# A change to a kernel

A Trainium2 kernel in raw Bass. Each change is traced through the code before it is run; then its result is given, and at the end why.

## The inputs

From the reference program:

~~~python
D_MODEL = 1024
BATCH = 1
SEQ = 256
DEPTH = 2
D_FF = 2816
EPS = 1e-6
Q_BLOCK = 128
NEG_INF = -1e30
MLA_HEADS = 8
MLA_NOPE_DIM = 64
MLA_ROPE_DIM = 32
MLA_V_DIM = 64
MLA_Q_RANK = 256
MLA_KV_RANK = 128
ROPE_BASE = 10000.0
DIFF_HEADS = 8
DIFF_HEAD_DIM = 32
POOL_WINDOWS = (2, 4, 8, 16)
POOL_GROUP = 128
POOL_WIDTH = POOL_GROUP * len(POOL_WINDOWS)
N_BRANCH = 3
BRANCH_WIDTH = 512
DIFF_QK = DIFF_HEADS * 2 * DIFF_HEAD_DIM
DIFF_V = DIFF_HEADS * 2 * DIFF_HEAD_DIM
GATE_WIDTH = N_BRANCH * D_MODEL
IN_SPLITS = (MLA_Q_RANK, MLA_KV_RANK, MLA_ROPE_DIM, DIFF_QK, DIFF_QK, DIFF_V, POOL_WIDTH, GATE_WIDTH)
IN_WIDTH = sum(IN_SPLITS)
SB_HEADS = 8
SB_HEAD_DIM = D_MODEL // SB_HEADS
SB_WIDTH = SB_HEADS * SB_HEAD_DIM
SB_BLOCK = 128
S5_WIDTH = D_MODEL // 2
S5_GROUP = 16
S5_GROUPS = S5_WIDTH // S5_GROUP
S5_STATE = 64
S5_DT_MIN = 1e-3
S5_DT_MAX = 1e-1
EVEN_IN = 4 * SB_WIDTH + 2 * S5_WIDTH
EVEN_MIX = SB_WIDTH + S5_WIDTH
GLA_HEADS = 4
GLA_KEY = D_MODEL // 2
def setup_inputs(seed=0):
    out = dict(first_inputs(seed))
    for name, value in second_inputs(seed + 1).items():
        if name != "x":
            out[name + "_2"] = value
    return out
def setup_inputs(seed=0):
    import zlib
    import numpy as np
    out = dict(_drawn_inputs(seed))
    spreads = {}
    factors = {'ffn1_norm': 3.031,
     'mla_q_norm': 8.0,
     'mla_kv_norm': 8.0,
     'pool_b': 5.53,
     'sb_q_norm_g_2': 8.0,
     'sb_k_norm_g_2': 8.0,
     's5_lambda_re_2': 64.0,
     's5_lambda_im_2': 32.856,
     's5_log_dt_2': 35.016,
     's5_b_re_2': 45.296,
     's5_b_im_2': 46.92,
     's5_c_re_2': 46.624,
     's5_c_im_2': 46.128,
     's5_b_glu_2': 25.773,
     'gla_o_norm_g_2': 17.35}
    for name, (base, spread) in spreads.items():
        noise = np.random.default_rng([zlib.crc32(name.encode()), seed]).standard_normal(out[name].shape)
        drawn = base * np.exp(spread * noise) if base else spread * noise
        out[name] = __import__('jax').numpy.asarray(drawn.astype(out[name].dtype))
    for name, factor in factors.items():
        out[name] = (out[name] * factor).astype(out[name].dtype)
    return out
~~~

## The kernel

This version passes the check below. Parts that the changes do not touch are left out, as marked.

~~~python
from contextlib import ExitStack
from itertools import accumulate
import numpy as np
import concourse.bass as bass
from concourse import mybir
ALU = mybir.AluOpType
ACT = mybir.ActivationFunctionType
AX = mybir.AxisListType
F32 = mybir.dt.float32
F32R = mybir.dt.float32r
I32 = mybir.dt.int32
P = 128
SEQ = 256
D = 1024
DT = D // P
# ... lines 16 to 19 left out
SLOT = 2048
# ... lines 21 to 25 left out
FC = 2 * P
FF_STEPS = D_FF // FC
HEADS = 8
NOPE, ROPE, VD = 64, 32, 64
QK = NOPE + ROPE
MLA_SCALE = QK ** -0.5
DH = 32
DIFF_SCALE = DH ** -0.5
# ... lines 34 to 36 left out
BR = 512
T_TRI, T_CAUSAL, T_STRICT, T_CHUNK = 0, 128, 512, 640
T_SEG, T_CNT, T_INVF, T_SIGN = 768, 1024, 1088, 1089
T_TIME, T_IDENT, T_WIDTH = 1090, 1346, 1474
V_N1, V_NM, V_N2, V_QN, V_KVN, V_SUB = 0, 8, 16, 24, 26, 27
# ... lines 42 to 44 left out
S_CQ, S_CKV, S_DQ, S_UQ, S_UKV, S_DK, S_DV, S_POOL, S_GATE = 0, 1, 2, 4, 5, 6, 8, 10, 12
S_BRANCH, S_OUT, MIX_SLOTS = 24, 30, 34
# ... lines 47 to 66 stand in the diff
TABLE_STEPS = (7, 8, 9)
TABLE_SLOTS = [3 * s + 2 for s in TABLE_STEPS]
LINE, ROOM = 8, 128
def below(rows):
    return (LINE - rows // 4) % ROOM
THREE, SQUARE, FULL, ENTRY = -64, 64, 0, 32
# ... lines 73 to 79 stand in the diff
ODD_AT = [below(FULL if G_V <= n < G_OUT else THREE) for n in range(ODD_SLOTS)]
FIRST_AT, APART_AT, LAST_AT = ffn_at((3, 6)), ffn_at(()), ffn_at(TABLE_SLOTS + [TABLE_SLOTS[1] + 1])
AT = (FIRST_AT + MIX_AT + APART_AT + (APART_AT + MIX_AT + APART_AT) * (DEPTH - 2) + APART_AT + MIX_AT + LAST_AT
# ... lines 83 to 87 left out
    def __init__(self, sem, base=0):
        self.sem, self.base = sem, base
    def __call__(self, count):
        return self.sem, self.base + count
class Core:
    def __init__(self, nc, ctx, weights):
# ... lines 94 to 100 left out
        self.tab = sb("table", [P, T_WIDTH])
        self.constants = sb("constants", [P, 2])
        self.eps, self.quarter = self.constants[:, 0:1], self.constants[:, 1:2]
        self.wh = sb("w_high", [P, RING, SLOT + ROOM], F32R)
        self.wl = sb("w_low", [P, RING, SLOT + ROOM], F32R)
        self.rstd = sb("rstd", [P, SEQ + 2])
        self.h = sb("resid", [P, DT, SEQ])
        self.x = sb("x", [P, 2, DT, SEQ], F32R)
        self.xh, self.xl = self.x[:, 0], self.x[:, 1]
        with ExitStack() as inner:
            self.parts = inner.enter_context(nc.sbuf_tensor("sum_parts", [P, 2, SEQ], F32R))
# ... lines 112 to 115 left out
        self.ones = sb("ones", [P, 5, P])
# ... lines 117 to 119 left out
        self.ps = ctx.enter_context(nc.psum_tensor("ps", [P, 8, 512], F32))
        self.landed = [self.sem(f"landed{j}") for j in range(RING)]
        self.hi_made, self.lo_made, self.done = self.sem("hi_made"), self.sem("lo_made"), self.sem("bank_filled")
# ... lines 123 to 128 left out
        self.narrow = {}
# ... lines 130 to 133 left out
    def bank(self, b, width=512):
        return self.ps[:, b, 0:width]
    def halves(self, b):
        return self.ps[:, b, :].rearrange("p (a t) -> p a t", a=2)
# ... lines 138 to 159 left out
    def scale(self, n):
        return self.rstd[:, 0:SEQ].unsqueeze(1).to_broadcast([P, n, SEQ])
    def scale_column(self, t):
        return self.rstd[:, SEQ + t:SEQ + t + 1]
    def made(self, n):
        return PAIR_PARTS if n < 2 else PAIR_PARTS + THIRD_PARTS + n - 2
# ... lines 166 to 179 left out
    def split_low(self, dve, n):
# ... lines 181 to 187 left out
        gained, gain, f = self.narrow[n]
# ... lines 189 to 194 left out
        return self.narrow[n][2] if n in self.narrow and self.narrow[n][2] else SIZES[n]
# ... lines 196 to 198 left out
    def weights_at(self, n, kt, width):
        return (self.slot(w, n)[:, 0:kt * width].rearrange("p (k n) -> p k n", k=kt) for w in (self.wh, self.wl))
def exact3(pe, out, ah, al, bh, bl, start, stop):
    pe.matmul(out, ah, bh, start=start, stop=False, skip_group_check=True)
    pe.matmul(out, ah, bl, start=False, stop=False, skip_group_check=True)
    return pe.matmul(out, al, bh, start=False, stop=stop, skip_group_check=True)
# ... lines 205 to 207 left out
def four_columns(pe, out, w, x):
    for half in range(2):
        for q in range(4):
            k = 4 * half + q
            mm = pe.matmul(out[QUAD * q:QUAD * q + QUAD, :], w[:, k, :], x[:, k, :], start=(half == 0), stop=(half == 1),
                           skip_group_check=True)
    return mm
# ... lines 215 to 217 left out
        for n, bank in enumerate(banks):
# ... lines 219 to 226 left out
def project(c, pe, bank, n, kt, norm=None, tokens=False, width=FC, copies=None, midway={}):
    wh, wl = c.weights_at(n, kt, width)
# ... lines 229 to 237 left out
        xh, xl = (c.xh, c.xl) if copies is None or k >= COPIED else (copies[:, 0], copies[:, 1])
# ... lines 239 to 249 left out
def values_half(c, pe, banks, n, half, between=None):
    wh, wl = c.weights_at(n, DT // 2, 2 * FC)
    pe.wait_ge(c.lo_made, c.made(n))
    for i, bank in enumerate(banks):
# ... lines 254 to 264 left out
B_SUM, COPIED = 3, 1
class Norm:
    def __init__(self, c, i, gain, fed, tokens=None, bank=B_SUM):
        self.c, self.gain, self.fed, self.spare, self.bank = c, gain, fed, c.rt, bank
        self.turned = None if tokens is None else Tally(c.column_made, tokens)
        self.x_high, self.x_low = (Tally(s, 4 * (i - 1) + PIECES) for s in (c.xh_made, c.xl_made))
        self.squared = Tally(c.sq_made, 4 * i)
        self.summed, self.averaged = Tally(c.sum_made, i), Tally(c.mean_made, i)
# ... lines 273 to 311 left out
    def mean(self, pe):
        self.average(pe).then_inc(self.c.mean_made, 1)
# ... lines 314 to 322 left out
    def columns(self, dve):
        c = self.c
        for t in range(2):
            f = slice(t * P, (t + 1) * P)
            ins = dve.tensor_tensor_reduce(self.spare[:, f], c.rstd[:, f], c.tab[:, T_IDENT:T_IDENT + P], 1.0, 0.0, ALU.mult,
                                           ALU.add, c.rstd[:, SEQ + t:SEQ + t + 1])
        ins.then_inc(c.column_made, 1)
# ... lines 330 to 346 left out
    def mean(self, pe):
        pe.wait_ge(self.share_made, 1)
        super().mean(pe)
# ... lines 350 to 363 left out
    def mean(self, pe):
        c, e = self.c, self.e
        pe.wait_ge(e.sum_made, 1)
        pe.matmul(c.bank(B_SUM + 1, SEQ), c.ones[:, 0, :], e.sq[:, 2, :], start=True, stop=True).then_inc(c.mean_made, 1)
# ... lines 368 to 378 left out
    def columns(self, dve):
        c, e = self.c, self.e
        for t in range(2):
            f = slice(t * P, (t + 1) * P)
            ins = dve.tensor_tensor_reduce(e.mix[:, f], e.mix[:, f], c.tab[:, T_IDENT:T_IDENT + P], 1.0, 0.0, ALU.mult,
                                           ALU.add, e.turn[:, t:t + 1])
        c.dve_link(ins)
        dve.scalar_tensor_tensor(out=e.turn[:, 2:4], in0=e.turn[:, 0:2], scalar=EPS, in1=e.turn[:, 0:2], op0=ALU.mult,
                                 op1=ALU.mult)
        dve.reciprocal(c.rstd[:, SEQ:SEQ + 2], e.turn[:, 0:2]).then_inc(c.column_made, 1)
# ... lines 389 to 406 left out
        self.c, self.b, self.base, self.units = c, b, base, units
        self.norm, self.next, self.before, self.aside = norm, following, before, aside
# ... lines 409 to 411 left out
        self.filled = Tally(c.done, units)
    def scalar(self, act):
        c, b, base = self.c, self.b, self.base
# ... lines 415 to 448 left out
        c, b, base = self.c, self.b, self.base
        scale = c.scale(2)
# ... lines 451 to 499 left out
        c, b, base = self.c, self.b, self.base
# ... lines 501 to 546 left out
        c, b, base = self.c, self.b, self.base
# ... lines 548 to 572 left out
        c, b, base = self.c, self.b, self.base
        scale = c.scale(2)
# ... lines 575 to 614 left out
        c, b, base = self.c, self.b, self.base
# ... lines 616 to 678 left out
    for part in PI_PARTS:
        ln(dve.scalar_tensor_tensor(out=ang, in0=turns, scalar=-part, in1=ang, op0=ALU.mult, op1=ALU.add))
    ln(dve.tensor_scalar(ang, ang, PI_LOW, -PI_LOW, ALU.min, ALU.max))
class Setup(Nothing):
    def __init__(self, c, ctx, x, first, table, pos, vectors):
        self.c, self.x, self.first, self.table, self.pos, self.vectors, self.norm = c, x, first, table, pos, vectors, None
# ... lines 685 to 689 left out
        self.rows, self.weights = self.room[:, :, 0, :], self.room[:, :, 1:3, :]
# ... lines 691 to 725 left out
    def sync(self, sp):
# ... lines 727 to 731 left out
        for b, s in enumerate((self.half_in, c.landed[2])):
            half = slice(b * SLOT // 2, (b + 1) * SLOT // 2)
# ... lines 734 to 820 left out
            act.activation(c.sin[:, :], self.ang[:, :], ACT.Sin).then_inc(self.sines_made, 1)
            act.activation(c.cos[:, :], self.turns[:, :], ACT.Sin).then_inc(self.sines_made, 1)
# ... lines 823 to 830 stand in the diff
         + [(n, 0, "resid") for n in range(S_OUT, MIX_SLOTS)])
def unit_of(n, part=0):
    return next(u for u, x in enumerate(UNITS) if x[:2] == (n, part))
FIRST_KV, FIRST_PAIRED, FIRST_BRANCH = unit_of(S_UKV), unit_of(S_DK), unit_of(S_BRANCH)
def unit_bank(u):
    if FIRST_KV <= u < FIRST_KV + 3:
        return B_S + 1 + u - FIRST_KV
    if u == FIRST_KV + 3:
# ... lines 839 to 855 stand in the diff
    merged_low=4, x_copied=1)
class MixerBuffers:
    def __init__(self, c, ctx):
        sb = lambda n, shape, dt=F32: ctx.enter_context(c.nc.sbuf_tensor(f"mix_{n}", shape, dt))
        self.arena = sb("arena", [P, 10, SEQ])
        self.kr = sb("k_rope", [P, SEQ])
        self.q, self.k, self.v = sb("q", [P, HEADS, SEQ]), sb("k", [P, HEADS, SEQ]), sb("v", [P, 2, HEADS * VD])
        self.dq, self.dk, self.dv = sb("dq", [P, 4, SEQ]), sb("dk", [P, 4, SEQ]), sb("dv", [P, 2, BR])
        self.pp = sb("pool_in", [P, 4, PAD + SEQ])
        self.sc, self.pr = sb("scores", [P, 2, 3 * P]), sb("probs", [P, 2, 3 * P])
        self.bias = sb("bias", [P, 2, 3 * P])
        self.pt = sb("probs_t", [P, 2, 3 * P])
        self.mx, self.nm, self.rs, self.rr = (sb(n, [P, 4]) for n in ("max", "neg_max", "row_sum", "inv_sum"))
# ... lines 869 to 876 left out
class Mixer:
    def __init__(self, c, m, l, base, units, norm, following):
# ... lines 879 to 886 stand in the diff
        return self.m.bias[:, 0, 0:QUAD]
    def half_spread(self):
        return self.m.bias[:, 1, 0:P]
    def diff_root(self):
        return self.m.arena[:, 0, :]
    def gate(self, b, i):
# ... lines 893 to 898 stand in the diff
        c, m, t = self.c, self.m, self.t
        flat = m.arena[:, :, :].rearrange("p a t -> p (a t)")
        pa, pb = (flat[:, i * 4 * (PAD + SEQ):(i + 1) * 4 * (PAD + SEQ)].rearrange("p (g t) -> p g t", g=4)
                  for i in range(2))
        pool.wait_ge(*self.norm.x_low(4))
# ... lines 904 to 910 stand in the diff
            pool.tensor_scalar(m.bias[:, h % 2, :], c.dist[:, :], -SLOPES[h] / DIFF_SCALE, None,
                               ALU.mult).then_inc(t["bias_made"].sem, 1)
        make_bias(0)
        make_bias(1)
        pool.wait_ge(*t["q_roped"](1))
# ... lines 916 to 918 left out
        pool.wait_ge(*t["read_d"](emptied(unit_of(S_POOL + 1))))
# ... lines 920 to 925 left out
        for h in range(2, HEADS):
            make_bias(h)
# ... lines 928 to 934 stand in the diff
            c.split_high(act, base + n + RING)
        def evac(u):
            n, part, _ = UNITS[u]
            bank = unit_bank(u)
            act.wait_ge(*self.filled(u))
# ... lines 940 to 949 left out
            ins.then_inc(t["read_a"].sem, 1)
        def tanh(n):
            act.wait_ge(*t["read_d"](emptied(unit_of(n))))
            act.activation(self.gate_of(n), self.gate_of(n), ACT.Tanh, scale=0.5).then_inc(t["gated"].sem, 1)
        def exps(a):
            maps, scale = (1, MLA_SCALE) if a < HEADS else (2, DIFF_SCALE)
            act.wait_ge(*t["max_made"](a + 1))
            if a:
                act.wait_ge(*t["turned"](a))
            for mm in range(maps):
                for j, cols in enumerate((slice(0, P), slice(P, 3 * P))):
                    i = 2 * mm + j
                    ins = act.activation(m.pr[:, mm, cols], m.sc[:, mm, cols], ACT.Exp, bias=m.nm[:, i:i + 1], scale=scale,
                                         accum_out=m.rs[:, i:i + 1])
            ins.then_inc(t["exped"].sem, 1)
        def copy_turned(a):
            act.wait_ge(*t["turned"](a + 1))
            if a >= 2:
                act.wait_ge(*t["pv_done"](a - 1))
            act.activation(m.pt[:, a % 2, :], c.bank(B_T, 3 * P), ACT.Copy).then_inc(t["turned_copied"].sem, 1)
        def diff_square(p):
            act.wait_ge(*t["o_read"](HEADS // 2 + p + 1))
            act.activation(m.dq[:, p, :], od[:, p, :], ACT.Square).then_inc(t["d_sq"].sem, 1)
        def out_high(p):
            act.wait_ge(*t["pv_done"](2 * p + 2))
# ... lines 975 to 993 stand in the diff
        for p in range(4):
            evac(unit_of(S_UKV, p))
        after(S_UQ)
# ... lines 997 to 999 left out
        act.wait_ge(*self.norm.turned(1))
# ... lines 1001 to 1020 left out
        def merged_high(i):
            act.wait_ge(*t["merged"](i + 5))
            o = m.yh[:, 2 * i:2 * i + 2, :] if i < 2 else m.ph[:, 2 * i - 4:2 * i - 2, :]
            act.activation(o, self.merged(i), ACT.Copy).then_inc(t["merged_high"].sem, 1)
        for n in range(S_BRANCH, S_OUT):
            if n == S_BRANCH:
                act.preload_act_table(ACT.Sqrt)
                act.wait_ge(*t["d_step"](2))
                act.activation(self.diff_root(), c.bank(B_SUMS, SEQ), ACT.Sqrt, bias=c.eps[:, 0:1], scale=1.0 / (2 * DH)).then_inc(t["d_step"].sem, 1)
# ... lines 1030 to 1033 left out
            if n == S_BRANCH + 1:
                act.wait_ge(*t["d_step"](6))
                act.activation(m.yh[:, 4:8, :], m.dk[:, :, :], ACT.Copy).then_inc(t["d_step"].sem, 1)
# ... lines 1037 to 1041 left out
            self.next.square(act, b)
        after(MIX_SLOTS - 1)
# ... lines 1044 to 1050 stand in the diff
                  for i in range(2))
        cqh, cql, kvh, kvl = m.yh[:, 4:6], m.yl[:, 4:6], m.yh[:, 6:7], m.yl[:, 6:7]
        od = m.v[:, :, :].rearrange("p t (a n) -> p (t a) n", n=SEQ)
        def after(n):
            c.split_low(dve, base + n + RING)
        def evac(n):
# ... lines 1057 to 1069 stand in the diff
            elif n >= S_GATE:
                o = self.gate_of(n)
            else:
                i = 2 * (n - S_POOL)
                o = m.pp[:, i:i + 2, PAD:]
            dve.tensor_tensor(o, ps, c.scale(2), ALU.mult).then_inc(t["read_d"].sem, 1)
        def turned(r, rc, x, cos, sin):
            swap = [(i + ROPE // 2) % ROPE for i in range(ROPE)]
            ln(dve.stream_shuffle(r, x, swap))
            ln(dve.tensor_tensor(rc, x, cos, ALU.mult))
            ln(dve.tensor_tensor(r, r, sin, ALU.mult))
# ... lines 1081 to 1098 left out
        def normalise(a):
            diff = a >= HEADS
            pr, rr = m.pr, m.rr
# ... lines 1102 to 1118 left out
        def take_out(a):
# ... lines 1120 to 1122 left out
            if a < HEADS:
                dve.wait_ge(*t["o_high"](p + 1))
                dve.tensor_tensor(m.yl[:, p, :], c.bank(B_O, SEQ), m.yh[:, p, :].bitcast(F32),
                                  ALU.subtract).then_inc(t["o_read"].sem, 1)
            else:
                dve.wait_ge(*t["pv_done"](a + 1))
                dve.tensor_copy(od[:, p - HEADS // 2, :], c.bank(B_O, SEQ)).then_inc(t["o_read"].sem, 1)
        def halves():
            sums, spread, ones = self.half_sums(), self.half_spread(), m.bias[:, 0, QUAD:QUAD + 2]
            for i in range(2):
                rows = slice(P // 2 * i, P // 2 * i + P // 2)
                for x in range(2):
                    dve.memset(sums[rows, QUAD // 2 * x:QUAD // 2 * x + QUAD // 2], float(i == x))
            firsts = c.tab[:, T_IDENT:T_IDENT + P].rearrange("p (g two i) -> p two i g", two=2, i=QUAD // 2)[:, :, 0, :]
            ln(dve.tensor_reduce(ones, firsts, AX.X, ALU.add))
            dve.tensor_copy(spread.rearrange("p (two f) -> p two f", two=2),
                            ones.unsqueeze(2).to_broadcast([P, 2, P // 2])).then_inc(t["d_step"].sem, 1)
        def pool_average(g):
            s = (pa, pb)[g % 2]
            dve.wait_ge(*t["pool_step"](4))
            ln(dve.tensor_tensor(s[:, g, PAD:2 * PAD], s[:, g, PAD:2 * PAD], c.tab[:, T_CNT + PAD * g:T_CNT + PAD * g + PAD],
# ... lines 1144 to 1192 stand in the diff
        after(S_UKV)
        dve.wait_ge(*t["lam_exp"](1))
        ln(dve.tensor_tensor(m.nlam[:, :], m.lam_s[:, 1:2], m.lam_s[:, 0:1], ALU.subtract))
        dve.tensor_tensor(m.nlam[:, :], m.nlam[:, :], V[:, V_INIT:V_INIT + 1], ALU.subtract).then_inc(t["lam_made"].sem, 1)
# ... lines 1197 to 1224 left out
        for n in range(S_BRANCH, S_OUT):
            b, half = BRANCH_ORDER[(n - S_BRANCH) // 2], (n - S_BRANCH) % 2
# ... lines 1227 to 1232 left out
                                         op1=ALU.mult).then_inc(t["read_d"].sem, 1)
# ... lines 1234 to 1255 left out
        for n in range(S_OUT, MIX_SLOTS):
            u, b = unit_of(n), n - S_OUT
            h = c.h[:, 2 * b:2 * b + 2, :]
            dve.wait_ge(*self.filled(u))
# ... lines 1260 to 1265 left out
        after(MIX_SLOTS - 1)
    def tensor(self, pe):
# ... lines 1268 to 1274 stand in the diff
            v = bank_user(u)
            if v is not None:
                kind = UNITS[v][2]
                pe.wait_ge(*(self.resid(emptied(v) - 1) if kind == "resid" else t["read_a" if kind == "act" else "read_d"](emptied(v))))
            return unit_bank(u)
        def plain(n, norm=None, midway={}):
            u = unit_of(n)
            b = bank_free(u)
            if n == FROM_COPIES[0]:
                pe.wait_ge(*t["x_copied"](1))
            project(c, pe, b, base + n, DT, norm=norm, copies=m.copies if n in FROM_COPIES else None,
                    midway=midway).then_inc(c.done, 1)
        def half_slot(n):
            half = n - S_DV
            units = [unit_of(n + 1 - half, i) for i in range(2)]
# ... lines 1290 to 1296 stand in the diff
            for q, o, k in blocks:
                for g in range(4):
                    pair, r = (a + g) // 2, slice(NOPE * (g % 2), NOPE * (g % 2) + NOPE)
# ... lines 1300 to 1323 left out
            mm.then_inc(t["turned"].sem, 1)
# ... lines 1325 to 1354 left out
        def out_part(n, kks):
            u = unit_of(n)
            b = bank_free(u) if kks[0] == 0 else unit_bank(u)
            wh, wl = c.weights_at(base + n, DT, FC)
            pe.wait_ge(c.lo_made, c.made(base + n))
            for kk in kks:
                if n == S_OUT and kk % 2 == 0:
                    pe.wait_ge(*t["merged_low"](kk // 2 + 1))
                xh, xl = (m.yh[:, kk, :], m.yl[:, kk, :]) if kk < 4 else (m.ph[:, kk - 4, :], m.pl[:, kk - 4, :])
                for i in range(2):
                    f = slice(i * P, (i + 1) * P)
# ... lines 1366 to 1398 stand in the diff
        wh, wl = c.weights_at(n, 2, HEADS * QK)
        for p in range(3):
            b = bank_free(unit_of(S_UQ, p))
# ... lines 1402 to 1406 left out
            mm.then_inc(c.done, 1)
        n = base + S_UKV
        pe.wait_ge(c.lo_made, c.made(n))
        wh, wl = (c.slot(w, n) for w in (c.wh, c.wl))
        for p in range(2):
# ... lines 1412 to 1415 left out
            mm.then_inc(c.done, 1)
# ... lines 1417 to 1442 left out
        for n in range(S_BRANCH, S_OUT):
            b = BRANCH_ORDER[(n - S_BRANCH) // 2]
            wh, wl = c.weights_at(base + n, 4, BR)
# ... lines 1446 to 1465 left out
SB_HEADS, SB_DIM = 8, 128
# ... lines 1467 to 1470 left out
UT = S5_W // P
E_FINAL, E_NORM, E_QG, E_KG, E_RE, E_IM, E_DT = 0, 8, 16, 17, 18, 34, 50
E_D, E_BG, O_NORM, O_BG, O_G = 66, 70, 74, 82, 86
# ... lines 1474 to 1481 left out
class Parameters:
    def __init__(self, s5, vec, small, cc, turned, sems):
        self.s5, self.vec, self.cc, self.turned = s5, vec, cc, turned
# ... lines 1485 to 1497 left out
    def angles(self, eng, ln):
        E, T = self.vec, S5_TILES
# ... lines 1500 to 1519 left out
    def coefficient(self, eng, ln):
        E, T = self.vec, S5_TILES
        re, im = E[:, E_RE:E_RE + T], E[:, E_IM:E_IM + T]
        mul = lambda o, u, v: ln(eng.tensor_tensor(o, u, v, ALU.mult))
        add = lambda o, u, v: ln(eng.tensor_tensor(o, u, v, ALU.add))
# ... lines 1525 to 1574 left out
QK_SLOTS, PAIRS = 8, SB_HEADS // 2
# ... lines 1576 to 1578 left out
def even_unit(n, part=0):
# ... lines 1580 to 1594 left out
        self.za, self.rot = sb("za", [P, 8, SEQ]), sb("s5_rot", [P, 4 * SEQ])
        self.decay, self.turn, self.gain = sb("decay", [P, S5_TILES]), sb("turn", [P, S5_TILES]), sb("gain", [P, DT])
# ... lines 1597 to 1600 left out
        self.ident, self.mask = sb("ident", [P, P], F32R), sb("mask", [P, 2, P], F32R)
# ... lines 1602 to 1615 left out
        self.turned = flat(self.za[:, 0:4, :]).rearrange("p (c t n) -> p c t n", c=2, t=S5_TILES)
# ... lines 1617 to 1739 left out
class Even:
    def __init__(self, c, e, base, units, norm, following):
        self.c, self.e, self.base, self.units, self.norm, self.next = c, e, base, units, norm, following
        self.resid = Tally(c.resid_done, 4 * 6)
        sem = lambda n: c.sem(f"even_{n}")
        self.read_a, self.read_d = sem("bank_read_act"), sem("bank_read_dve")
# ... lines 1746 to 1753 left out
    def filled(self, u):
        halves = sum(u >= even_unit(n) for n in (A_V, A_V + 2))
        return self.c.done, self.units + u + halves + 1
    def emptied(self, u):
        kind, count = EVEN_UNITS[u][2], even_emptied(u)
        return {"act": (self.read_a, count), "dve": (self.read_d, count), "resid": self.resid(count)}[kind]
# ... lines 1760 to 1770 left out
        banks = slice(3, 5) if b in (1, 3, 7) else slice(6, 8)
# ... lines 1772 to 1795 left out
    def scalar(self, act):
        c, e, base = self.c, self.e, self.base
        E = e.vec
        def after(n):
            c.split_high(act, base + n + RING)
# ... lines 1801 to 1823 left out
        def columns(j):
            t, gain = (e.q, e.qg) if j < 4 else (e.k, E[:, E_KG:E_KG + 1])
            act.wait_ge(self.q_wide, j + 1)
            act.activation(t[:, 2 * (j % 4):2 * (j % 4) + 2, :], self.wide(j).rearrange("p (h t) -> p h t", h=2), ACT.Copy,
                           scale=gain[:, 0:1]).then_inc(self.q_n, 1)
# ... lines 1829 to 1904 left out
        c, e, base = self.c, self.e, self.base
        E, ln = e.vec, c.dve_link
        def after(n):
            c.split_low(dve, base + n + RING)
        def evac(n):
            u = even_unit(n)
            dve.wait_ge(*self.filled(u))
            if n < A_ZA:
                o = (e.u[:, 2 * n:2 * n + 2, :] if n < A_ZB else self.z(n)).rearrange("p a (two k) -> p a two k", two=2)
                dve.tensor_tensor(o, c.halves(even_bank(u)).rearrange("p a (k two) -> p a two k", two=2),
                                  c.scale(2).rearrange("p a (k two) -> p a two k", two=2), ALU.mult).then_inc(self.read_d, 1)
            else:
                dve.tensor_tensor(self.z(n), c.halves(even_bank(u)), c.scale(2), ALU.mult).then_inc(self.read_d, 1)
# ... lines 1918 to 2032 left out
    def tensor(self, pe):
        c, e, base = self.c, self.e, self.base
        E = e.vec
        def bank_free(u):
            if u == A_IN_AMID:
                pe.wait_ge(*self.norm.fed(3))
            elif u >= 3:
                pe.wait_ge(*self.emptied(u - 3))
            return even_bank(u)
# ... lines 2042 to 2207 left out
        self.c, self.o, self.E, self.base, self.norm, self.out = c, o, E, base, norm, out
        c.narrow[base + G_R] = c.dist[:, 0:DT * QUAD].rearrange("p (k n) -> p k n", k=DT), norm.gain, 0
        self.before = Tally(c.resid_done, 4 * 6)
        sem = lambda n: c.sem(f"odd_{n}")
        self.read_a, self.read_d, self.added = sem("bank_read_act"), sem("bank_read_dve"), sem("out_added")
# ... lines 2213 to 2219 left out
    def filled(self, n):
        return self.c.done, FILLED[self.base + n]
    def filled_half(self, n):
        return self.c.done, FILLED[self.base + n - (n - G_V) % 2 + 1] - 1 + (n - G_V) % 2
    def emptied(self, n):
        return {"act": self.read_a, "dve": self.read_d, "add": self.added}[odd_by(n)], odd_emptied(n)
# ... lines 2226 to 2243 left out
        c, o, base, E = self.c, self.o, self.base, self.E
        H, every = GLA_HEADS, self.every
        def after(n):
            c.split_high(act, base + n + RING)
        def evac(n):
            i, t = (n - G_V) % 2, o.v if n < G_Z else o.z
            f = slice(2 * FC * ((n - G_V) // 2 % 2), 2 * FC * ((n - G_V) // 2 % 2) + 2 * FC)
            act.wait_ge(*self.filled_half(n))
            act.activation(t[:, i, f], c.bank(odd_bank(n)), ACT.Copy if n < G_Z else ACT.Silu,
                           scale=c.scale_column(i)).then_inc(self.read_a, 1)
# ... lines 2254 to 2322 left out
        c, o, base, E = self.c, self.o, self.base, self.E
        H, every, chunks, ln = GLA_HEADS, self.every, self.chunks, c.dve_link
        q, k, x, a, g, e1, kd, kx, sc = o.q, o.k, o.x, o.a, o.g, o.e1, o.kd, o.kx, o.sc
        def after(n):
            c.split_low(dve, base + n + RING)
        def evac(n):
            dve.wait_ge(*self.filled(n))
            bank = odd_bank(n)
            if n == G_R:
                dve.tensor_tensor(o.r[:, :], c.bank(bank, SEQ), c.rstd[:, 0:SEQ], ALU.mult).then_inc(self.read_d, 1)
                return
            t, i = (q, G_Q.index(n)) if n in G_Q else (k, n - G_K)
            dve.tensor_tensor(t[:, 2 * i:2 * i + 2, :], c.halves(bank), c.scale(2), ALU.mult).then_inc(self.read_d, 1)
# ... lines 2336 to 2434 left out
        c, o, base, E = self.c, self.o, self.base, self.E
        H = GLA_HEADS
        q, k, v, sc, sz, kd, kx = o.q, o.k, o.v, o.sc, o.sz, o.kd, o.kx
        ident = c.tab[:, T_IDENT:T_IDENT + P]
        def bank_free(n):
            if n >= 3:
                pe.wait_ge(*self.emptied(n - 3))
            else:
                pe.wait_ge(*self.before(6 + n))
            return odd_bank(n)
# ... lines 2445 to 2562 left out
def model_kernel(nc, x, first, pos, table, weights, vectors, second, out):
    with ExitStack() as ctx:
# ... lines 2565 to 2569 left out
        gain = lambda at: c.vec[:, at:at + DT]
# ... lines 2571 to 2584 left out
        setup.norm, norms[0].rows, norms[0].share_made = norms[0], setup.rows, setup.share_made
# ... lines 2586 to 2639 left out
def tiles(w, cols):
    k, n = w.shape
    return w.reshape(k // P, P, n // cols, cols).transpose(2, 1, 0, 3).reshape(n // cols, P, -1)
def half_tiles(w, cols):
    t = tiles(w, cols)
    return t.reshape(len(t), P, 2, -1).transpose(0, 2, 1, 3).reshape(2 * len(t), P, -1)
def slots(parts):
    parts = [a for p in parts for a in p]
    out = np.zeros((len(parts), P, SLOT), np.float32)
    for n, a in enumerate(parts):
        out[n, :, :a.shape[-1]] = a
    return out
# ... lines 2652 to 2656 left out
def ffn_slots(gate, up, down):
    down = down.reshape(FF_STEPS, 2, P, D).transpose(0, 2, 1, 3).reshape(FF_STEPS, P, -1)
    out = np.zeros((FF_SLOTS, P, SLOT), np.float32)
    for at, parts in ((gate_at, tiles(gate, FC)), (up_at, tiles(up, FC)), (down_at, down)):
        for s, part in enumerate(parts):
            out[at(s)] = part
    return out
# ... lines 2664 to 2674 stand in the diff
def rows(v):
    return v.reshape(-1, P).T
# ... lines 2677 to 2691 left out
def shape_table():
# ... lines 2693 to 2702 left out
    half = ROPE // 2
# ... lines 2704 to 2711 left out
    return slots([tiles(x, FC) for x in (u, zb, za, q, k)] + [half_tiles(v, 2 * FC), tiles(w_glu, S5_W), tiles(w_out, P)])
# ... lines 2713 to 2726 left out
    for part, (bs, cs) in enumerate((("s5_b_re_2", "s5_c_re_2"), ("s5_b_im_2", "s5_c_im_2"))):
# ... lines 2728 to 2774 left out
~~~

## The check

Each version is built for the chip and then run in the instruction-level simulator with its race detector on. The run must end, and the outputs must be finite and agree with the reference within bounds. A version can fail by a data race, a semaphore race, a deadlock, NaN or inf, wrong values, a read of memory that it has not written, or a refusal by the build. The simulator fills memory that was never written with NaN and refuses most reads of bytes that still belong to an earlier tile.

## Change 1, to the kernel above

~~~diff
--- before.py
+++ after.py
@@ -47,20 +47,20 @@
 A_U, A_ZB, A_ZA, A_Q, A_K, A_V, A_GLU, A_OUT, EVEN_SLOTS = 0, 2, 4, 8, 12, 16, 20, 21, 29
 G_R, G_Q, G_K, G_V, G_Z, G_OUT, ODD_SLOTS = 2, (0, 1), 3, 5, 9, 13, 17
 QUAD = 32
-KV_RANK = 128
+Q_RANK, KV_RANK = 256, 128
 EVEN_K = 12
 EVEN_OUT = EVEN_K * P
 FF_FILLS = [1] * (FF_SLOTS - 1) + [4]
 FF_TILES, SLOT_TILES = 2 * FF_STEPS, SLOT // FC
 FF_ENDS = [(FF_TILES * (p + 1) - 1) // SLOT_TILES for p in range(4)]
 APART_FILLS = [1] * (2 * FF_STEPS) + [2 if m in FF_ENDS and m < LAST else 1 for m in range(FF_STEPS)]
-MIX_FILLS = [{S_UQ: 3, S_UKV: 4}.get(n, 2 if n == S_DV + 1 or S_BRANCH <= n < S_OUT else 1) for n in range(MIX_SLOTS)]
+MIX_FILLS = [{S_CKV: 2, S_UQ: 3, S_UKV: 4}.get(n, 2 if n == S_DV + 1 or S_BRANCH <= n < S_OUT else 1) for n in range(MIX_SLOTS)]
 EVEN_FILLS = [2 if n in (A_V + 1, A_V + 3, A_GLU) else 1 for n in range(EVEN_SLOTS)]
 ODD_FILLS = [2 if n in (G_V + 1, G_V + 3, G_Z + 1, G_Z + 3, ODD_SLOTS - 1) else 1 for n in range(ODD_SLOTS)]
 FF_UNITS, MIX_UNITS = sum(FF_FILLS), sum(MIX_FILLS)
 FILLED = list(accumulate((APART_FILLS + MIX_FILLS + APART_FILLS) * (DEPTH - 1) + APART_FILLS + MIX_FILLS + FF_FILLS
                          + EVEN_FILLS + ODD_FILLS))
-MIX_SIZE = {S_CKV: DT * (KV_RANK + QUAD), S_UQ: 2 * HEADS * QK, S_UKV: HEADS * (NOPE + VD)}
+MIX_SIZE = {S_UQ: 2 * HEADS * QK, S_UKV: HEADS * (NOPE + VD)}
 SIZES = (([SLOT] * FF_SLOTS + [MIX_SIZE.get(n, SLOT) for n in range(MIX_SLOTS)] + [SLOT] * FF_SLOTS) * DEPTH
          + [EVEN_OUT if n >= A_OUT else SLOT for n in range(EVEN_SLOTS)]
          + [DT * QUAD if n == G_R else SLOT for n in range(ODD_SLOTS)])
@@ -73,7 +73,7 @@
 MIX_ENTRIES, EVEN_ENTRIES = (S_UQ, S_BRANCH + 2), (A_GLU,)
 def ffn_at(entries):
     return [below(ENTRY if n in entries else THREE) for n in range(FF_SLOTS)]
-MIX_AT = [below(FULL if S_DV <= n < S_POOL else ENTRY if n in MIX_ENTRIES else THREE)
+MIX_AT = [below(FULL if n < S_DQ or S_DV <= n < S_POOL else ENTRY if n in MIX_ENTRIES else THREE)
           for n in range(MIX_SLOTS)]
 EVEN_AT = [below(SQUARE if A_Q <= n < A_V else FULL if A_V <= n < A_GLU else ENTRY if n in EVEN_ENTRIES else THREE)
            for n in range(EVEN_SLOTS)]
@@ -823,8 +823,9 @@
 FROM_COPIES = [n for n in range(S_GATE, S_BRANCH - 1) if n != S_GATE + 2]
 BRANCH_ORDER = (0, 2, 1)
 GATE_ORDER = (2, 0, 1)
-B_S, B_POOL, B_T, B_O, B_SUMS, B_SPREAD = 2, 4, 6, 7, 3, 4
-UNITS = ([(n, 0, "dve") for n in range(S_UQ)] + [(S_UQ, p, "act") for p in range(3)]
+B_S, B_POOL, B_T, B_O, B_SUMS, B_SPREAD, B_DQ = 2, 4, 6, 7, 3, 4, 4
+LATENTS = Q_RANK + KV_RANK + ROPE
+UNITS = ([(S_CQ, 0, None), (S_CKV, 0, "act"), (S_CKV, 1, "dve")] + [(n, 0, "dve") for n in range(S_DQ, S_UQ)] + [(S_UQ, p, "act") for p in range(3)]
          + [(S_UKV, p, "act") for p in range(4)] + [(n, 0, "dve") for n in range(S_DK, S_DV)]
          + [(S_DV, 0, None), (S_DV + 1, 0, "act"), (S_DV + 1, 1, "act")] + [(n, 0, "dve") for n in range(S_POOL, S_BRANCH)]
          + [(n, p, "dve") for n in range(S_BRANCH, S_OUT) for p in range(2)]
@@ -839,17 +840,19 @@
         return 1
     if UNITS[u][2] is None:
         return None
+    if UNITS[u][0] == S_DQ + 1:
+        return B_DQ
     whole = sum(x[2] is not None for x in UNITS[FIRST_PAIRED:u])
     if FIRST_PAIRED <= u < FIRST_BRANCH:
         return whole % 2
-    return (u + 2) % 3 if u >= FIRST_BRANCH else u % 3
+    return (u + 1) % 3 if u >= FIRST_BRANCH else (u - 1) % 3
 def bank_user(u):
     return next((v for v in range(u - 1, -1, -1) if unit_bank(v) == unit_bank(u)), None)
 def emptied(u):
     return sum(x[2] == UNITS[u][2] for x in UNITS[:u + 1])
 MIX_SEMS = dict(
-    read_a=emptied(unit_of(S_DV + 1, 1)), read_d=emptied(unit_of(S_OUT - 1, 1)), latent_sq=3, latent_sum=1, latent_rt=1,
-    latent_n=3, latent_hi=2, latent_lo=2, latent_diag=1, latent_wide=1, fold_made=2, krope_step=4, q_roped=1,
+    read_a=emptied(unit_of(S_DV + 1, 1)), read_d=emptied(unit_of(S_OUT - 1, 1)), latent_sq=2, latent_sum=1, latent_rt=1,
+    latent_scale=1, latent_turned=1, latent_hi=2, latent_lo=2, krope_step=2, q_roped=1,
     scored=16, scores_read=16, max_made=16, exped=16, probs_made=16, turned=16, turned_copied=16, pv_done=16, o_high=4,
     o_read=8, bias_made=8, lam_sum=1, lam_exp=1, lam_made=2, pool_zero=3, pool_step=4, pool_avg=4, pool_w=1, pool_y=4,
     pool_h=1, pool_l=1, gated=S_BRANCH - S_GATE, d_sq=4, d_step=8, merged=8, merged_high=4,
@@ -879,8 +882,8 @@
         self.c, self.m, self.base, self.units, self.norm, self.next = c, m, base, units, norm, following
         self.resid = following.fed
         self.t = {n: Tally(m.sems[n], l * MIX_SEMS[n]) for n in MIX_SEMS}
-        self.fold = m.pt[:, 1, 0:P]
-        c.narrow[base + S_CKV] = m.pt[:, 0, 0:DT * QUAD].rearrange("p (k n) -> p k n", k=DT), norm.gain, DT * KV_RANK
+        self.rows = m.arena[:, 2:6, :].rearrange("p (x a) t -> p x (a t)", x=2)
+        self.squares = (m.arena[:, 0, :], m.arena[:, 1, 0:KV_RANK]), (m.arena[:, 6, :], m.arena[:, 7, 0:KV_RANK])
     def filled(self, u):
         return self.c.done, self.units + u + 1
     def half_sums(self):
@@ -893,6 +896,12 @@
         return (self.m.q, self.m.k, self.c.sq)[b][:, 2 * i:2 * i + 2, :]
     def merged(self, i):
         return self.m.q[:, 2 * i:2 * i + 2, :]
+    def latent_bank(self, x):
+        return self.c.bank(unit_bank(unit_of(S_CKV, x)))
+    def key_columns(self, x):
+        return self.latent_bank(x)[:, LATENTS - ROPE:LATENTS].unsqueeze(1).to_broadcast([P, P // ROPE, ROPE])
+    def key_rows(self, x):
+        return self.rows[:, x, Q_RANK + KV_RANK:].rearrange("p (g i) -> p g i", i=ROPE)
     def gate_of(self, n):
         return self.gate(GATE_ORDER[(n - S_GATE) // 4], (n - S_GATE) % 4)
     def gpsimd(self, pool):
@@ -904,7 +913,7 @@
         for part, x in enumerate((c.xh, c.xl)):
             ins = pool.tensor_scalar(m.copies[:, part], x[:, 0:COPIED, :].bitcast(F32), 1.0, None, ALU.mult)
         ins.then_inc(t["x_copied"].sem, 1)
-        pool.wait_ge(*t["krope_step"](4))
+        pool.wait_ge(*t["krope_step"](2))
         def make_bias(h):
             if h >= 2:
                 pool.wait_ge(*t["scores_read"](HEADS + h - 1))
@@ -928,7 +937,6 @@
     def scalar(self, act):
         c, m, t, base = self.c, self.m, self.t, self.base
         V = c.vec
-        cq, ckv, nrm = m.arena[:, 0:2], m.arena[:, 2:3], m.arena[:, 3:6]
         cqh, kvh = m.yh[:, 4:6], m.yh[:, 6:7]
         od = m.v[:, :, :].rearrange("p t (a n) -> p (t a) n", n=SEQ)
         def after(n):
@@ -975,19 +983,28 @@
             act.activation(m.yh[:, p, :], c.bank(B_O, SEQ), ACT.Copy).then_inc(t["o_high"].sem, 1)
         after(S_CQ)
         self.norm.root(act)
+        for x in range(2):
+            act.wait_ge(*self.filled(unit_of(S_CKV, x)))
+            for j, (cols, n) in enumerate(((slice(0, Q_RANK), Q_RANK), (slice(Q_RANK, LATENTS - ROPE), KV_RANK))):
+                ins = act.activation(self.squares[x][j], self.latent_bank(x)[:, cols], ACT.Square, scale=float(n ** -0.5),
+                                     accum_out=m.rs[:, 2 * x + j:2 * x + j + 1])
+            ins.then_inc(t["latent_sq"].sem, 1)
         after(S_CKV)
-        act.wait_ge(*t["read_d"](2))
-        act.activation(nrm[:, 0:2, :], cq[:, :, :], ACT.Square).then_inc(t["latent_sq"].sem, 1)
-        act.activation(nrm[:, 2, :], ckv[:, 0, :], ACT.Square).then_inc(t["latent_sq"].sem, 1)
         act.wait_ge(*t["latent_sum"](1))
-        act.activation(m.rs[:, :], c.bank(B_T, 4), ACT.Sqrt, bias=c.eps[:, 0:1]).then_inc(t["latent_rt"].sem, 1)
+        act.activation(m.rs[:, :], m.rs[:, :], ACT.Sqrt, bias=c.eps[:, 0:1]).then_inc(t["latent_rt"].sem, 1)
+        act.wait_ge(*t["latent_scale"](1))
+        act.activation(self.rows[:, 0, 0:Q_RANK], self.latent_bank(0)[:, 0:Q_RANK], ACT.Copy, scale=m.rr[:, 0:1])
+        act.activation(self.rows[:, 0, Q_RANK:LATENTS - ROPE], self.latent_bank(0)[:, Q_RANK:LATENTS - ROPE], ACT.Copy,
+                       scale=m.rr[:, 1:2])
+        act.activation(self.key_rows(0), self.key_columns(0), ACT.Copy, scale=c.scale_column(0)).then_inc(t["read_a"].sem, 1)
         act.preload_act_table(ACT.Exp)
         after(S_DQ)
-        act.wait_ge(*t["latent_n"](3))
-        act.activation(cqh[:, :, :], nrm[:, 0:2, :], ACT.Copy).then_inc(t["latent_hi"].sem, 1)
-        act.activation(kvh[:, 0, :], nrm[:, 2, :], ACT.Copy).then_inc(t["latent_hi"].sem, 1)
-        act.wait_ge(*t["krope_step"](3))
-        act.activation(m.kr[:, :], c.bank(B_O, SEQ), ACT.Copy).then_inc(t["krope_step"].sem, 1)
+        act.wait_ge(*t["latent_turned"](1))
+        for i in range(2):
+            ins = act.activation(cqh[:, i, :], c.halves(B_T)[:, i, :], ACT.Copy, scale=V[:, V_QN + i:V_QN + i + 1])
+        ins.then_inc(t["latent_hi"].sem, 1)
+        act.activation(kvh[:, 0, :], c.halves(B_O)[:, 0, :], ACT.Copy, scale=V[:, V_KVN:V_KVN + 1]).then_inc(t["latent_hi"].sem, 1)
+        act.activation(m.kr[:, :], c.halves(B_O)[:, 1, :], ACT.Copy).then_inc(t["krope_step"].sem, 1)
         after(S_DQ + 1)
         for p in range(3):
             evac(unit_of(S_UQ, p))
@@ -1044,7 +1061,6 @@
     def vector(self, dve):
         c, m, t, base = self.c, self.m, self.t, self.base
         V, ln = c.vec, c.dve_link
-        cq, ckv, nrm = m.arena[:, 0:2], m.arena[:, 2:3], m.arena[:, 3:6]
         rot, rcos = m.arena[:, 6:8], m.arena[:, 8:10]
         flat = m.arena[:, :, :].rearrange("p a t -> p (a t)")
         pa, pb = (flat[:, i * 4 * (PAD + SEQ):(i + 1) * 4 * (PAD + SEQ)].rearrange("p (g t) -> p g t", g=4)
@@ -1057,13 +1073,7 @@
             u = unit_of(n)
             ps = c.halves(unit_bank(u))
             dve.wait_ge(*self.filled(u))
-            if n == S_CKV:
-                dve.tensor_tensor(m.kr[:, :], ps[:, 1, :], c.rstd[:, 0:SEQ], ALU.mult).then_inc(t["krope_step"].sem, 1)
-                dve.tensor_tensor(ckv[:, 0, :], ps[:, 0, :], c.rstd[:, 0:SEQ], ALU.mult).then_inc(t["read_d"].sem, 1)
-                return
-            if n == S_CQ:
-                o = cq[:, :, :]
-            elif n < S_UQ:
+            if n < S_UQ:
                 o = m.dq[:, 2 * (n - S_DQ):2 * (n - S_DQ) + 2, :]
             elif n < S_DV:
                 o = m.dk[:, 2 * (n - S_DK):2 * (n - S_DK) + 2, :]
@@ -1144,49 +1154,49 @@
                                  ALU.mult))
             dve.scalar_tensor_tensor(out=m.pp[:, g, PAD:], in0=s[:, g, PAD:], scalar=1.0 / POOL_W[g], in1=m.pp[:, g, PAD:],
                                      op0=ALU.mult, op1=ALU.subtract).then_inc(t["pool_avg"].sem, 1)
-        summed = m.pt[:, 0, DT * QUAD:DT * QUAD + QUAD]
-        dve.tensor_reduce(summed, c.tab[:, T_IDENT:T_IDENT + P].rearrange("p (g i) -> p i g", i=QUAD), AX.X,
-                          ALU.add).then_inc(t["fold_made"].sem, 1)
-        dve.wait_ge(*t["fold_made"](1))
-        dve.tensor_copy(self.fold.rearrange("p (g i) -> p g i", i=QUAD),
-                        summed.unsqueeze(1).to_broadcast([P, 4, QUAD])).then_inc(t["fold_made"].sem, 1)
         ln(dve.tensor_tensor(m.lam_p[:, :, :], V[:, V_LAM:V_LAM + 64].rearrange("p (a d) -> p a d", a=2),
                              V[:, V_LAM + 64:V_LAM + 128].rearrange("p (a d) -> p a d", a=2), ALU.mult))
         dve.tensor_reduce(m.lam_s[:, :], m.lam_p[:, :, :], AX.X, ALU.add).then_inc(t["lam_sum"].sem, 1)
         dve.tensor_tensor(m.subl[:, :], V[:, V_SUB:V_SUB + 1], V[:, V_INIT + 1:V_INIT + 2], ALU.mult).then_inc(t["lam_made"].sem, 1)
         self.norm.reciprocal(dve)
-        evac(S_CQ)
-        evac(S_CKV)
-        after(S_CQ)
+        self.norm.columns(dve)
+        dve.wait_ge(*self.norm.turned(1))
         dve.wait_ge(*t["latent_sq"](2))
-        dve.tensor_tensor(nrm[:, 0, :], nrm[:, 0, :], nrm[:, 1, :], ALU.add).then_inc(t["latent_sq"].sem, 1)
-        after(S_CKV)
+        for x in range(2):
+            ins = dve.tensor_scalar(m.rs[:, 2 * x:2 * x + 2], m.rs[:, 2 * x:2 * x + 2], c.scale_column(x), c.scale_column(x),
+                                    ALU.mult, ALU.mult)
+        ins.then_inc(t["latent_sum"].sem, 1)
         dve.wait_ge(*t["latent_rt"](1))
         ln(dve.reciprocal(m.rr[:, :], m.rs[:, :]))
-        dve.tensor_tensor(rot[:, :, :].rearrange("p a t -> p (a t)").rearrange("p (a t) -> p a t", a=4),
-                          c.tab[:, T_IDENT:T_IDENT + P].unsqueeze(1).to_broadcast([P, 4, P]),
-                          m.rr[:, :].unsqueeze(2).to_broadcast([P, 4, P]), ALU.mult).then_inc(t["latent_diag"].sem, 1)
+        for x in range(2):
+            ins = dve.tensor_scalar(m.rr[:, 2 * x:2 * x + 2], m.rr[:, 2 * x:2 * x + 2], c.scale_column(x), None, ALU.mult)
+        ins.then_inc(t["latent_scale"].sem, 1)
+        dve.wait_ge(*t["latent_scale"](1))
+        dve.wait_ge(*self.filled(unit_of(S_CKV, 1)))
+        dve.tensor_scalar(self.rows[:, 1, 0:Q_RANK], self.latent_bank(1)[:, 0:Q_RANK], m.rr[:, 2:3], None, ALU.mult)
+        dve.tensor_scalar(self.rows[:, 1, Q_RANK:LATENTS - ROPE], self.latent_bank(1)[:, Q_RANK:LATENTS - ROPE],
+                          m.rr[:, 3:4], None, ALU.mult)
+        dve.tensor_scalar(self.key_rows(1), self.key_columns(1), c.scale_column(1), None, ALU.mult).then_inc(t["read_d"].sem, 1)
+        after(S_CQ)
+        after(S_CKV)
+        evac(S_DQ)
+        dve.wait_ge(*t["latent_hi"](2))
+        for i in range(2):
+            ins = dve.scalar_tensor_tensor(out=cql[:, i, :], in0=c.halves(B_T)[:, i, :], scalar=V[:, V_QN + i:V_QN + i + 1],
+                                           in1=cqh[:, i, :].bitcast(F32), op0=ALU.mult, op1=ALU.subtract)
+        ins.then_inc(t["latent_lo"].sem, 1)
+        dve.scalar_tensor_tensor(out=kvl[:, 0, :], in0=c.halves(B_O)[:, 0, :], scalar=V[:, V_KVN:V_KVN + 1],
+                                 in1=kvh[:, 0, :].bitcast(F32), op0=ALU.mult, op1=ALU.subtract).then_inc(t["latent_lo"].sem, 1)
+        after(S_DQ)
         dve.wait_ge(*t["krope_step"](1))
         turned(rcos[:, 1, :], rcos[:, 0, :], m.kr[:, :], c.cos[:, :], c.sin[:, :])
         dve.tensor_tensor(m.kr[:, :], rcos[:, 0, :], rcos[:, 1, :], ALU.add).then_inc(t["krope_step"].sem, 1)
-        dve.wait_ge(*t["latent_wide"](1))
-        for i in range(2):
-            dve.scalar_tensor_tensor(out=nrm[:, i, :], in0=cq[:, i, :], scalar=V[:, V_QN + i:V_QN + i + 1],
-                                     in1=c.halves(B_T)[:, 0, :], op0=ALU.mult, op1=ALU.mult).then_inc(t["latent_n"].sem, 1)
-        dve.scalar_tensor_tensor(out=nrm[:, 2, :], in0=ckv[:, 0, :], scalar=V[:, V_KVN:V_KVN + 1],
-                                 in1=c.halves(B_T)[:, 1, :], op0=ALU.mult, op1=ALU.mult).then_inc(t["latent_n"].sem, 1)
-        evac(S_DQ)
-        dve.wait_ge(*t["latent_hi"](2))
-        dve.tensor_tensor(cql[:, :, :], nrm[:, 0:2, :], cqh[:, :, :].bitcast(F32), ALU.subtract).then_inc(t["latent_lo"].sem, 1)
-        dve.tensor_tensor(kvl[:, 0, :], nrm[:, 2, :], kvh[:, 0, :].bitcast(F32), ALU.subtract).then_inc(t["latent_lo"].sem, 1)
-        self.norm.columns(dve)
-        after(S_DQ)
         evac(S_DQ + 1)
         after(S_DQ + 1)
         q_rope = m.arena[:, 0:2]
         both = lambda x: x[:, :].unsqueeze(1).to_broadcast([P, 2, SEQ])
         dve.wait_ge(*t["read_a"](emptied(unit_of(S_UQ, 0))))
-        dve.wait_ge(*t["krope_step"](4))
+        dve.wait_ge(*t["krope_step"](2))
         turned(rot[:, :, :], rcos[:, :, :], q_rope, both(c.cos), both(c.sin))
         dve.tensor_tensor(m.q[:, HEADS // 2:HEADS // 2 + 2, :], rcos[:, :, :], rot[:, :, :], ALU.add).then_inc(t["q_roped"].sem, 1)
         after(S_UQ)
@@ -1268,7 +1278,6 @@
         c, m, t, base = self.c, self.m, self.t, self.base
         V = c.vec
         ident = c.tab[:, T_IDENT:T_IDENT + P]
-        nrm, rot = m.arena[:, 3:6], m.arena[:, 6:8]
         cqh, cql, kvh, kvl = m.yh[:, 4:6], m.yl[:, 4:6], m.yh[:, 6:7], m.yl[:, 6:7]
         od = m.v[:, :, :].rearrange("p t (a n) -> p (t a) n", n=SEQ)
         def bank_free(u):
@@ -1290,7 +1299,7 @@
             values_half(c, pe, (unit_bank(u) if half else bank_free(u) for u in units), base + n, half)
         def four_scores(a):
             pe.wait_ge(*t["q_roped"](1))
-            pe.wait_ge(*t["krope_step"](4))
+            pe.wait_ge(*t["krope_step"](2))
             if a:
                 pe.wait_ge(*t["scores_read"](a))
             blocks = ((slice(0, P), slice(0, P), slice(0, P)), (slice(P, SEQ), slice(P, 3 * P), slice(0, SEQ)))
@@ -1366,33 +1375,36 @@
                     mm = exact3(pe, c.halves(b)[:, i, :], wh[:, kk, f], wl[:, kk, f], xh, xl,
                                 kk == 0 and i == 0, kk == DT - 1)
             return mm
-        plain(S_CQ, norm=self.norm)
-        n, u = base + S_CKV, unit_of(S_CKV)
-        b = bank_free(u)
-        wh, wl = c.weights_at(n, DT, KV_RANK)
-        pe.wait_ge(c.lo_made, c.made(n))
-        for kk in range(DT):
-            exact3(pe, c.halves(b)[:, 0, :], wh[:, kk, :], wl[:, kk, :], c.xh[:, kk, :], c.xl[:, kk, :], kk == 0, kk == DT - 1)
-        self.norm.mean(pe)
-        four_columns(pe, c.halves(b)[:, 1, :], c.narrow[n][0], c.h).then_inc(c.done, 1)
-        def latent_sums():
-            pe.wait_ge(*t["latent_sq"](3))
-            for i, part in enumerate((0, 2)):
+        def latents(n):
+            half = n - S_CQ
+            banks = [unit_bank(u) if half else bank_free(u) for u in (unit_of(S_CKV, 0), unit_of(S_CKV, 1))]
+            wh, wl = c.weights_at(base + n, DT // 2, 2 * FC)
+            pe.wait_ge(c.lo_made, c.made(base + n))
+            for k in range(DT // 2):
+                kk = half * DT // 2 + k
+                if kk % 2 == 0:
+                    pe.wait_ge(*self.norm.x_low(kk // 2 + 1))
+                if kk == DT - 1:
+                    self.norm.mean(pe)
                 for x in range(2):
-                    mm = pe.matmul(c.bank(B_T)[:, 2 * i + x:2 * i + x + 1], nrm[:, part, x * P:(x + 1) * P],
-                                   c.ones[:, 1 + i, 0:1], start=True, stop=True)
-            mm.then_inc(t["latent_sum"].sem, 1)
-        def latent_factors():
-            pe.wait_ge(*t["latent_diag"](1))
-            pe.matmul(c.bank(B_T), c.ones[:, 3, :], rot[:, :, :].rearrange("p a t -> p (a t)"), start=True,
-                      stop=True).then_inc(t["latent_wide"].sem, 1)
-        def key_sum():
-            pe.wait_ge(*t["fold_made"](2))
-            pe.wait_ge(*t["krope_step"](2))
-            pe.matmul(c.bank(B_O, SEQ), self.fold, m.kr[:, :], start=True, stop=True).then_inc(t["krope_step"].sem, 1)
+                    s = slice(x * P, (x + 1) * P)
+                    mm = exact3(pe, c.bank(banks[x], LATENTS), c.xh[:, kk, s], c.xl[:, kk, s], wh[:, k, 0:LATENTS],
+                                wl[:, k, 0:LATENTS], kk == 0, kk == DT - 1)
+                    if kk == DT - 1:
+                        mm.then_inc(c.done, 1)
+            if not half:
+                mm.then_inc(c.done, 1)
+        def latent_turn():
+            pe.wait_ge(*t["read_a"](emptied(unit_of(S_CKV, 0))))
+            pe.wait_ge(*t["read_d"](emptied(unit_of(S_CKV, 1))))
+            for x in range(2):
+                for j in range(4):
+                    mm = pe.transpose(c.halves(B_T + j // 2)[:, j % 2, x * P:(x + 1) * P], self.rows[:, x, j * P:(j + 1) * P], ident)
+            mm.then_inc(t["latent_turned"].sem, 1)
+        latents(S_CQ)
+        latents(S_CKV)
         plain(S_DQ)
-        latent_sums()
-        plain(S_DQ + 1, midway={3: latent_factors, 6: key_sum})
+        plain(S_DQ + 1, midway={3: latent_turn})
         n = base + S_UQ
         pe.wait_ge(c.lo_made, c.made(n))
         pe.wait_ge(*t["latent_lo"](2))
@@ -2664,11 +2676,12 @@
 def mixer_slots(w_in, w_uq, w_ukv, w_branch, w_out):
     cut = np.cumsum((0, 256, KV_RANK + ROPE, 512, 512, 512, 512))
     cq, ckv, dq, dk, dv, pool = (w_in[:, a:b] for a, b in zip(cut, cut[1:]))
-    ckv = np.concatenate([tiles(ckv[:, 0:KV_RANK], KV_RANK), tiles(ckv[:, KV_RANK:], ROPE)], 2)
+    latents = np.zeros((D, 2 * FC), np.float32)
+    latents[:, 0:cut[2]] = np.concatenate([cq, ckv], 1)
     by_part = lambda w, a: np.concatenate([x.reshape(len(w), -1) for x in np.split(w.reshape(len(w), HEADS, -1), [a], 2)], 1)
     uq = np.roll(by_part(w_uq, NOPE), HEADS * ROPE, 1)
     gate = [w_in[:, cut[-1] + D * b:cut[-1] + D * (b + 1)] for b in GATE_ORDER]
-    return slots([tiles(cq, FC), ckv, tiles(dq, FC), tiles(uq, HEADS * QK),
+    return slots([half_tiles(latents, 2 * FC), tiles(dq, FC), tiles(uq, HEADS * QK),
                   tiles(by_part(w_ukv, NOPE), HEADS * P),
                   tiles(dk, FC), half_tiles(dv, BR), tiles(pool, FC)] + [tiles(g, FC) for g in gate]
                  + [tiles(w_branch[b], BR) for b in BRANCH_ORDER] + [tiles(w_out, FC)])
~~~

### Trace

1. Inventory, in diff order.
 - Constants: `MIX_FILLS` gives S_CKV 2 fills; `MIX_SIZE` drops S_CKV; `MIX_AT` changes the offsets of slots 0 and 1.
 - `UNITS`, `unit_bank`: unit 0 has no bank, S_CKV has an act and a dve unit, and S_DQ+1 moves to `B_DQ` = 4.
 - `MIX_SEMS`: latent_* and krope_step counts change.
 - Mixer: `fold` and `narrow` go; `rows` is arena 2:6, `squares` arena 0, 1, 6, 7; key helpers are added.
 - gpsimd: krope wait becomes 2.
 - scalar: squares with sums, row copies, then high parts and kr from banks 6 and 7.
 - vector: early `columns`, factors in rs/rr, row copies, low parts by subtraction.
 - tensor: `latents`, `latent_turn`.
 - Host: packed latent weights.

2. Units and banks. The new list is u0 none, u1 S_CKV/0, u2 S_CKV/1, u3 and u4 S_DQ, u5-7 UQ, u8-11 UKV, u12 onward paired. `(u - 1) % 3` gives u1=0, u2=1, u3=2, u5=1, u6=2, u7=0; u4 takes 4. UKV gets 3, 4, 5, 1. Branch units use `(u + 1) % 3` with u one larger, so the old banks remain. Reuse: u5 waits u2 (read_d 1), u6 waits u3 (read_d 2), u7 waits u1 (read_a 1). For u9, `bank_user` returns u4 (read_d 3), if the omitted UKV line calls `bank_free`; that line is left out.

3. Fill counts. `latents(S_CQ)` increments done once; `latents(S_CKV)` increments after x=0 and x=1 at kk=7. Values 1, 2, 3 match `self.units + u + 1` for u=0,1,2 and fills 1+2. Every later unit and fill moves by one alike.

4. Accumulation. LATENTS = 256+128+32 = 416 columns, below 512 of a bank. Half 0 runs kk=0..3, half 1 kk=4..7. `kk == 0` sets start once per bank; the last product at kk=7 stops it. lhsT is x `[128,128]`, rhs w `[128,416]`, giving tokens by latents. `norm.mean` at kk=7 writes bank 3, so its start clears no latent bits.

5. Could PE read x too early? kk=0,2,4,6 wait x_low 1..4, and the low part derives from the high. Bank 1 is now written after x_low(1), formerly after all pieces. Does the preceding FFN still have a reader on it? Its bank lines are left out, so this cannot be settled. Bank 4 is written only after x_low(4), by which time the residual pieces have been taken.

6. Weights. `half_tiles(latents, 512)` yields two `[P, 4*512]` slots, matching `weights_at(base + n, DT // 2, 2 * FC)`. `cut[2]` = 416 and the other columns are zero. The x operand carries the norm gain: the old narrow path needed `norm.gain` only because it used raw `c.h`.

7. Scaling. `columns` puts rstd for token x*128+p in column x. It reads rstd just after `reciprocal`, whose body is left out; the removed `evac(S_CQ)` read rstd at that place with only a PE fill wait. `turned(1)` then covers the pointer scalars. Square with scale n^-0.5 sums to mean(raw²). Multiplying twice by rstd, adding eps, root, reciprocal and one more rstd gives the right row factor. latent_sq reaches 2, and sum, rt and scale reach 1 each, as in the table. The two scalars share fp32.

8. Rows. `rows` is `[P,2,512]`; 256+128 latent values are followed by 4 copies of 32 key values, filling 512. ACT reads bank 0 and DVE bank 1. ACT's earlier square of bank 1 is closed by `latent_sq`. PE waits read_a 1 and read_d 1 before transposing. Are all rows covered? ACT and DVE complete in order, and the last copy on each carries the increment.

9. Transposes. j=0,1 fill bank 6, j=2 bank 7 half 0, j=3 bank 7 half 1, each for x=0,1. All fit. A start clears bits, not data. Four key copies land on partitions 32g+i, the shape that the fold produced.

10. Progress. DVE reaches `after(S_CQ)` after needing S_CKV fills and ACT's squares and roots. ACT needs no S_DQ result before producing its rows. PE in S_DQ+1 at midway 3 then waits for rows that both engines issue without S_DQ+1. DVE's `latent_hi(2)` needs ACT, whose `after(S_DQ)` needs S_DQ's finished fill. No cycle appears in the printed order.

11. Arena lifetimes. Squares in 0, 1, 6, 7 have no reader. kr uses 8, 9; UQ evacuates into 0:2 after `latent_lo(2)`; rot in 6, 7 is later still. The pool bias work waits krope 2, and what follows waits q_roped, after the transposes. The pt narrow and fold storage has no printed reader left. Is `kr` written twice unordered? DVE waits krope_step(1) for ACT's copy, then makes 2; all three printed old waits of 4 become 2.

12. Bank 7. After `kvh` increments latent_hi to 2, ACT issues `m.kr` from `c.halves(B_O)[:, 1, :]`. DVE, released by `latent_hi(2)`, reads bank 6 twice and then `c.halves(B_O)[:, 0, :]`. krope_step(1) is waited only after that, so nothing orders these two reads. The Trainium skill's PSUM page counts read against read in one bank and quadrant as a collision. Do they meet in time? ACT's 256-element copy is about (172+256)/1.2 = 357 ns and starts at once; DVE first spends two operations of about (120+256)/0.96 = 392 ns each. They are therefore apart in the usual schedule. Both are reads of disjoint halves, so no bytes race.

13. cql and kvl: `scalar_tensor_tensor` takes one PSUM input, one SBUF input and a pointer scalar, which is legal. The product repeats ACT's product before subtraction, so high plus low restores it. UQ waits latent_lo(2), the count made.

14. Weighing. Values, counts, shapes and progress close. The riskiest new access is the unordered pair of reads in bank 7, which changes no data and is separated by roughly 400 ns. Second is the earlier write of bank 1, whose FFN neighbours are unseen. If the version fails, a bank conflict is the likeliest form. For the row data, `pe.wait_ge(*t["read_a"](...))` with the read_d wait closes the main new handoff. The forecast is a pass, with that reserve.

Verdict before the run: it passes the check (chance of passing: 70 in 100).

### Result

The version failed with a data race.

~~~text
PsumBankConflict: PSUM bank conflict (core 0): DVE READ(ps) and the earlier Activation READ(ps) both use PSUM bank 7, partitions 0-31, and nothing orders them: the earlier instruction is Activation instruction #112 and engine DVE is only synchronized with Activation instructions through #111.
Prior Instruction I-930 : ACT Activation out=[dt.float32@mix_k_rope_set:[[256, 128], [1, 256]]] in=[dt.float32@ps_set+3840:[[4096, 128], [1, 256]], 0, 1, 0] func=ActivationFunctionType.Copy  update:S[mix_krope_step]++1
Current Instruction I-2858 : DVE TensorScalarPtr out=[dt.float32r@mix_y_low_set+1536:[[2048, 128], [1, 256]]] in=[dt.float32@ps_set+3584:[[4096, 128], [1, 256]], dt.float32@vectors_set+26:[[678, 128], [1, 1]], dt.float32@mix_y_high_set+1536:[[2048, 128], [1, 256]]] op0=AluOpType.mult reverse0=False op1=AluOpType.subtract reverse1=False apply_transpose=False is_tensor_scalar_addr=False is_scalar_tensor_tensor=True is_tensor_tensor_scan=False negate_second_output=False  update:S[mix_latent_lo]++1
~~~

## Trying a fix

Step 12 found this fault. Activation #112, I-930, is the `m.kr` copy from offset 3840, bank 7; DVE I-2858 is the `kvl` operation at offset 3584, the same bank. `latent_hi(2)` carries DVE only through #111. The existing `krope_step](1)` wait must precede `kvl`.

~~~diff
--- before.py
+++ after.py
@@ -1186,8 +1186,8 @@
                                            in1=cqh[:, i, :].bitcast(F32), op0=ALU.mult, op1=ALU.subtract)
         ins.then_inc(t["latent_lo"].sem, 1)
+        dve.wait_ge(*t["krope_step"](1))
         dve.scalar_tensor_tensor(out=kvl[:, 0, :], in0=c.halves(B_O)[:, 0, :], scalar=V[:, V_KVN:V_KVN + 1],
                                  in1=kvh[:, 0, :].bitcast(F32), op0=ALU.mult, op1=ALU.subtract).then_inc(t["latent_lo"].sem, 1)
         after(S_DQ)
-        dve.wait_ge(*t["krope_step"](1))
         turned(rcos[:, 1, :], rcos[:, 0, :], m.kr[:, :], c.cos[:, :], c.sin[:, :])
         dve.tensor_tensor(m.kr[:, :], rcos[:, 0, :], rcos[:, 1, :], ALU.add).then_inc(t["krope_step"].sem, 1)
~~~

ACT increments `krope_step` to 1 on the `m.kr` copy itself, so DVE enters bank 7 only after that read. ACT issues the copy directly after `kvh` with no wait between, so the moved wait closes no cycle, and no count changes. Both bank 6 reads are already ordered by `latent_hi(2)`. What remains is a fault hidden behind the first, chiefly the earlier write of bank 1 in step 5, whose neighbours are left out. Chance of passing: 85 in 100.

The patched version passed the check.

The pass confirms that the moved wait closes the reported pair and that no later fault was hidden behind it in this check; the patched version was not run on a chip. The patch cures the fault and changes no count. It gives up the unordered overlap of the `kvl` read with the `m.kr` copy. Issuing ACT's `m.kr` copy before the `kvh` copy would be another place to mend, not run.

## Why change 1 failed

By the Trainium skill's PSUM page, two engines need an order on a bank and quadrant even when both only read and their columns are disjoint. A semaphore orders only the ACT instructions up to the one that carries its increment. Before the change, `kvl` was made from `nrm` in SBUF, so DVE did not touch bank 7 here.

On a chip, an overlap would raise `PSUM_COLLISION` and mostly return wrong data. Whether it would overlap is unclear (not run): two DVE operations precede the read, while ACT goes straight to its copy.

The trace in hindsight. Step 12 found the exact pair and wrote "nothing orders these two reads", then dismissed it with "They are therefore apart in the usual schedule" and "no bytes race". Two assumptions were unchecked: that estimated durations (357 ns against two of 392 ns) count as an order, and that disjoint halves make it no race. The step had just cited the read-against-read rule, and the printed lines sufficed to apply it.

Step 14 repeated the error, calling the pair the riskiest access and still forecasting a pass. It should have ranked it as a fault certain on every schedule, because the checker tests for an ordering, not for timing.

Its second doubt, the earlier write of bank 1 from step 5, stands unchanged in the patched version, so the check did not object to it. The remaining counts in steps 2, 3 and 11 hold on recounting.

To carry over. When a change makes two engines access one PSUM bank in the same 32-partition quadrant, even if both only read, check that the later engine waits, before its first access, for an increment that shows the last access of the earlier engine complete. That access, or a later compute instruction of the same in-order engine, may carry the increment. An estimated gap in time or disjoint columns give no order.
